# A change to a kernel

A Trainium2 kernel in raw Bass. Each change is traced through the code before it is run; then its result is given, and at the end why.

## The inputs

From the reference program:

~~~python
D_MODEL = 1024
BATCH = 1
SEQ = 512
DEPTH = 1
EPS = 1e-5
GLA_HEADS = 4
GLA_DK = 128
GLA_DV = 256
GLA_RANK = 16
GLA_TAU = 16.0
GLA_CHUNK = 64
GLA_QK_DIM = GLA_HEADS * GLA_DK
GLA_V_DIM = GLA_HEADS * GLA_DV
SSD_DINNER = 2 * D_MODEL
SSD_HEADDIM = 64
SSD_HEADS = SSD_DINNER // SSD_HEADDIM
SSD_GROUPS = 4
SSD_HPG = SSD_HEADS // SSD_GROUPS
SSD_STATE = 128
SSD_CONV = 4
SSD_CONV_PAD = (1, 2)
SSD_CHUNK = 64
SSD_BC_DIM = SSD_GROUPS * SSD_STATE
SSD_CONV_DIM = SSD_DINNER + 2 * SSD_BC_DIM
N_EXPERTS = 32
TOP_K = 4
D_FF = D_MODEL
SWIGLU_LIMIT = 7.0
SWIGLU_ALPHA = 1.702
MOE_BLOCK = 128
IN_WIDTHS = (GLA_QK_DIM, GLA_QK_DIM, GLA_V_DIM, GLA_V_DIM, GLA_RANK, GLA_RANK,
             SSD_DINNER, SSD_CONV_DIM, 2 * SSD_HEADS, D_MODEL, D_MODEL)
D_IN_PROJ = sum(IN_WIDTHS)
kernel_name = 'hybrid_gla_ssd_moe_block'
_drawn_inputs = setup_inputs
def setup_inputs(seed: int = 0) -> dict:
    key = jax.random.key(seed)
    ks = iter(jax.random.split(key, 32))
    nrm = lambda shape, scale: jax.random.normal(next(ks), shape, jnp.float32) * scale
    gain = lambda shape: 1.0 + nrm(shape, 0.02)
    L = DEPTH
    u = jax.random.uniform(next(ks), (2, L, SSD_HEADS), jnp.float32)
    dt0 = jnp.exp(u * (math.log(0.1) - math.log(0.001)) + math.log(0.001))
    dt_bias = dt0 + jnp.log(-jnp.expm1(-dt0))
    a_log = jnp.log(jax.random.uniform(next(ks), (2, L, SSD_HEADS), jnp.float32, 1.0, 16.0))
    return {
        'x': nrm((BATCH, SEQ, D_MODEL), 1.0),
        'norm_mix_g': gain((L, D_MODEL)),
        'w_in': nrm((L, D_MODEL, D_IN_PROJ), D_MODEL ** -0.5),
        'gla_fw2_f': nrm((L, GLA_RANK, GLA_QK_DIM), GLA_RANK ** -0.5),
        'gla_fb_f': nrm((L, GLA_QK_DIM), 0.1),
        'gla_fw2_b': nrm((L, GLA_RANK, GLA_QK_DIM), GLA_RANK ** -0.5),
        'gla_fb_b': nrm((L, GLA_QK_DIM), 0.1),
        'gla_norm_g': gain((L, GLA_DV)),
        'conv_w': nrm((L, SSD_CONV, SSD_CONV_DIM), SSD_CONV ** -0.5),
        'conv_b': nrm((L, SSD_CONV_DIM), 0.02),
        'dt_bias_f': dt_bias[0],
        'dt_bias_b': dt_bias[1],
        'a_log_f': a_log[0],
        'a_log_b': a_log[1],
        'ssd_d': 1.0 + nrm((L, SSD_HEADS), 0.1),
        'ssd_norm_g': gain((L, SSD_DINNER)),
        'w_up_gla': nrm((L, GLA_V_DIM, D_MODEL), GLA_V_DIM ** -0.5),
        'w_up_ssd': nrm((L, SSD_DINNER, D_MODEL), SSD_DINNER ** -0.5),
        'w_out': nrm((L, D_MODEL, D_MODEL), D_MODEL ** -0.5),
        'norm_ffn_g': gain((L, D_MODEL)),
        'w_router': nrm((L, D_MODEL, N_EXPERTS), D_MODEL ** -0.5),
        'b_router': nrm((L, N_EXPERTS), 0.01),
        'w1': nrm((L, N_EXPERTS, D_MODEL, 2 * D_FF), D_MODEL ** -0.5),
        'b1': nrm((L, N_EXPERTS, 2 * D_FF), 0.01),
        'w2': nrm((L, N_EXPERTS, D_FF, D_MODEL), D_FF ** -0.5),
        'b2': nrm((L, N_EXPERTS, D_MODEL), 0.01),
        'norm_final_g': gain((D_MODEL,)),
    }
def setup_inputs(seed=0):
    import zlib
    import numpy as np
    out = dict(_drawn_inputs(seed))
    spreads = {}
    factors = {'gla_norm_g': 2.956, 'b1': 8.0, 'b2': 8.0, 'norm_final_g': 2.845}
    for name, (base, spread) in spreads.items():
        noise = np.random.default_rng([zlib.crc32(name.encode()), seed]).standard_normal(out[name].shape)
        drawn = base * np.exp(spread * noise) if base else spread * noise
        out[name] = jnp.asarray(drawn.astype(out[name].dtype))
    for name, factor in factors.items():
        out[name] = (out[name] * factor).astype(out[name].dtype)
    return out
~~~

## The kernel

This version passes the check below. Parts that the changes do not touch are left out, as marked.

~~~python
import numpy as np
from contextlib import ExitStack
import concourse.bass as bass
from concourse import mybir
F32 = mybir.dt.float32
I32 = mybir.dt.int32
F32R = mybir.dt.float32r
U32 = mybir.dt.uint32
ACT = mybir.ActivationFunctionType
ALU = mybir.AluOpType
AX = mybir.AxisListType
P = 128
SEQ = 512
D = 1024
NT = SEQ // P
NK = D // P
EPS = 1e-5
# ... lines 18 to 20 left out
DIN, HD, SH, GR, NS = 2048, 64, 32, 4, 128
HPG = SH // GR
GW = DIN // GR
TAPS = 4
# ... lines 25 to 35 left out
NE, TOPK, DFF = 32, 4, 1024
LIMIT, ALPHA = 7.0, 1.702
CAP = 96
WIDE = 128
ROUNDS = -(-SEQ // CAP)
SLOTS = ROUNDS * CAP
FAR = 4096.0
LEAST = 1e-37
RING = 8
SPLITS = 3
UNIT = 2048
# ... lines 47 to 55 left out
AT_XN, AT_RAW, AT_HI, AT_LO, AT_T = 0, 8192, 11264, 15360, 19456
N_ARENA = 50800
AT_GATES, AT_Y, AT_H3, AT_MISC = AT_T, AT_T + 8192, AT_T + 24576, AT_T + 28672
# ... lines 59 to 70 left out
def build(nc, x, norm_mix_g, w_in, fw2_f, fb_f, fw2_b, fb_b, gla_norm_g, conv_w, conv_b, dt_bias_f,
          dt_bias_b, a_log_f, a_log_b, ssd_d, ssd_norm_g, w_up_gla, w_up_ssd, w_out, norm_ffn_g,
          w_router, b_router, w1, b1, w2, b2, norm_final_g, out):
    with ExitStack() as ctx:
        def sem(name):
            return ctx.enter_context(nc.semaphore(name))
        base = [16512]
        def sb(name, cols, dt=F32):
# ... lines 79 to 81 left out
        ps = ctx.enter_context(nc.psum_tensor("ps", [P, 8, 512], F32))
        cum_d = nc.dram_tensor("cum_rows", (NT, GR, 2, HPG, P), F32).ap()
# ... lines 84 to 86 left out
        h_d = nc.dram_tensor("residual_rows", (SEQ, D), F32).ap()
        ident = sb("ident", P)
# ... lines 89 to 99 left out
        stat = sb("stat", 64)
# ... lines 101 to 103 left out
        def at(name, off, cols, dt=F32):
            assert off + cols <= N_ARENA, name
            return nc.alloc_sbuf_tensor_at(name, [P, cols], dt, offset=ARENA + 4 * off)
# ... lines 107 to 112 left out
        def take(cols, pad=8):
# ... lines 114 to 186 left out
        def three(dst, still, moving, first=True, last=True):
# ... lines 188 to 191 left out
        def tokens(t):
            return slice(t * P, (t + 1) * P)
# ... lines 194 to 247 left out
        par_T = sem("par_T")
        par_ok = sem("par_ok")
        x_sq = sem("x_sq")
        x_ms = sem("x_ms")
        x_sc = sem("x_sc")
        xT_ps = sem("xT_ps")
        xT_hi = sem("xT_hi")
        xT_lo = sem("xT_lo")
        ws_hi = sem("ws_hi")
        ws_lo = sem("ws_lo")
        small_ps = sem("small_ps")
        small_a = sem("small_a")
        dtT_ps = sem("dtT_ps")
# ... lines 261 to 436 left out
        def gla_act(act, h):
# ... lines 438 to 455 left out
            for t in range(NT):
                if t or h:
                    act.wait_ge(o_sq, h * 5 + t)
                nc.scalar.activation(o_junk, ps[:, 4 + t // 2, (t % 2) * DV:(t % 2 + 1) * DV], ACT.Square,
                                     accum_out=stat[:, 16 + t:17 + t]).then_inc(o_sq, 1)
# ... lines 461 to 477 left out
        def gla_dve(v, h):
# ... lines 479 to 514 left out
            for u in range(KG):
                rows = half_rows(u)
                nc.vector.tensor_copy(s_w[rows, :, half_rows(1 - u)], off_at(u)).then_inc(s_sel, 1)
            v.wait_ge(s_sel, h * 5 + 1)
            for u in range(KG):
                rows = half_rows(u)
# ... lines 521 to 687 left out
        def gla_vector(v):
# ... lines 689 to 749 left out
            for b in range(2):
# ... lines 751 to 754 left out
                for h in (2 * b, 2 * b + 1):
                    for d in range(2):
                        to = (2 * h + d) * SEQ
                        at_b = h * SEQ + d * HEADS * SEQ
                        src, dst = lsA[:, to:to + SEQ], cumg[:, at_b:at_b + SEQ]
                        if d:
                            src, dst = src[:, ::-1], dst[:, ::-1]
# ... lines 762 to 900 left out
        def ssd_pe(pe, g):
# ... lines 902 to 904 left out
            for i in range(5):
# ... lines 906 to 913 left out
                for c in range(4):
                    src = xcT[:, c, tokens(i)] if i < 4 else xcT[:, 4, tokens(c)]
# ... lines 916 to 960 left out
        def ssd_act(act, g):
# ... lines 962 to 988 left out
            for c in range(CTG):
                if g and c == 4:
                    act.wait_ge(in_ps, g * 6)
                nc.scalar.activation(xcT[:, c, :], x_raw[:, c, 1:1 + SEQ], ACT.Identity, scale=cvp[:, 1, c:c + 1],
                                     bias=cvp[:, TAPS, c:c + 1]).then_inc(cv_first, 1)
# ... lines 994 to 1034 left out
        def load_cum(sp, g, t):
            if g:
                sp.wait_ge(yi_ps, 4 * (g - 1) + t + 1)
            src = cum_d.rearrange("t g d h i -> t (g d h i)")[t:t + 1, g * 2 * HPG * P:(g + 1) * 2 * HPG * P]
# ... lines 1039 to 1082 left out
        def ssd_dve(v, g):
# ... lines 1084 to 1212 left out
            for c in range(4):
                v.wait_ge(y_hi_ok, g * 4 + c + 1)
                cols = slice(c * SEQ, (c + 1) * SEQ)
# ... lines 1216 to 1254 left out
        gf_in = sem("gf_in")
        h_in = sem("h_in")
        o_in = sem("o_in")
        y_in = [sem(f"y_in{g}") for g in range(GR)]
# ... lines 1259 to 1266 left out
        h_sq = sem("h_sq")
        h_ms = sem("h_ms")
        h_rt = sem("h_rt")
        h_v = sem("h_v")
        f_out = sem("f_out")
# ... lines 1272 to 1282 left out
        h3 = at("residual", AT_H3, NT * D)[:, :].rearrange("p (t d) -> p t d", t=NT)
# ... lines 1284 to 1292 left out
        ring = [at(n, o, RING // 2 * UNIT) for n, o in (("ring_a", AT_GATES), ("ring_b", AT_RAW))]
# ... lines 1294 to 1297 left out
        def load_up(sp, it, u, to):
            src = w1.rearrange("e k n -> (e k) n")[bass.ds(it % NE * D + u * P, P), :]
            sp.dma_start(slot(to, 1)[:, 0, :], src).then_inc(exp_w[to], 16)
        def load_down(sp, it, u, to):
            src = w2.rearrange("e k n -> (e k) n")[bass.ds(it % NE * DFF + u * 2 * P, 2 * P), :]
# ... lines 1303 to 1309 left out
        def out_piece(pe, n):
            _, j, t = pieces[n]
# ... lines 1312 to 1330 left out
        rt_v = sem("rt_v")
# ... lines 1332 to 1337 left out
        h_out = sem("h_out")
        w_hi, w_lo = (at(n, AT_MIX + i * SPLITS * UNIT, SPLITS * UNIT, F32R) for i, n in enumerate(("w_high", "w_low")))
# ... lines 1340 to 1345 left out
        x_hi, x_lo = (small_r(n, NK * WIDE) for n in ("rows_high", "rows_low"))
# ... lines 1347 to 1352 left out
        def take_b(cols):
            at0 = late[0]
            late[0] += cols
            assert late[0] <= AT_T - AT_LATE_B
            return late_b[:, at0:at0 + cols]
        def take_c(cols):
            at0 = late[1]
            late[1] += cols
            assert late[1] <= 4096
            return late_c[:, at0:at0 + cols]
        rank_m = take_b(NT * NE)
        iota_r = take_b(SLOTS + CAP)
# ... lines 1365 to 1371 stand in the diff
        top_v = take_b(NT * 8).rearrange("p (t k) -> p t k", t=NT)
        top_i = take_b(NT * 8).bitcast(U32).rearrange("p (t k) -> p t k", t=NT)
        one_hot = [take_b(TOPK * NE).rearrange("p (k e) -> p k e", k=TOPK) for _ in range(2)]
        chosen, before, e_all, g_dense = (take_b(NT * NE).rearrange("p (t e) -> p t e", t=NT) for _ in range(4))
        gsum = take_b(NT)
        tok_id = take_b(NT)
        iota_e = take_b(NE)
        iota_i = take_b(SLOTS + CAP).bitcast(I32)
        most = take_b(8)
# ... lines 1381 to 1387 stand in the diff
            if t == 0:
                pe.wait_ge(b_in, 16)
                pe.wait_ge(rt_a, 2)
            if t == 1:
                pe.wait_ge(rt_v, MOST_OK)
            a = (0, 2, 4, 0)[t]
            for n in range(2):
                last = nc.tensor.matmul(ps[:, a + n, :], g_T[0:NE, tokens(t)], b2_w[0:NE, n * 512:(n + 1) * 512], start=True, stop=True)
            last.then_inc(rt_ps, 1)
        def bias_dve(v, t):
            v.wait_ge(rt_ps, 4 + t)
            a = (0, 2, 4, 0)[t]
# ... lines 1400 to 1406 stand in the diff
                v.wait_ge(rt_v, MOST_OK + 2 * r)
# ... lines 1408 to 1416 stand in the diff
            pool.wait_ge(rt_p, 1)
            nc.gpsimd.tensor_copy(iota_r, iota_i).then_inc(rt_p, 1)
            pool.wait_ge(rt_p, 2)
            nc.gpsimd.iota(iota_i[:, 0:NE], pattern=[[1, NE]], base=0, channel_multiplier=0).then_inc(rt_p, 1)
# ... lines 1421 to 1424 left out
            pool.wait_ge(f_out, 16 * NT)
            pool.wait_ge(fT_ps, NT)
            for a in (x_hi, x_lo, a_hi, a_lo):
                spare = a[:, :].rearrange("p (c w) -> p c w", c=NK)[:, :, CAP:WIDE]
                nc.gpsimd.memset(spare.bitcast(F32), 0.0).then_inc(b1_lo, 1)
        s_oh = sem("s_oh")
        ix_ps = sem("ix_ps")
        ix_ok = sem("ix_ok")
        to_ok = sem("to_ok")
        xe_in = sem("xe_in")
# ... lines 1435 to 1439 left out
        w_lo_ok = sem("w_lo_ok")
        w_used = sem("w_used")
        gl_ok = sem("gl_ok")
        silu_ok = sem("silu_ok")
        glu_ok = sem("glu_ok")
        aT_tp = sem("aT_tp")
        a_hi_ok = sem("a_hi_ok")
        a_lo_ok = sem("a_lo_ok")
        ye_ok = sem("ye_ok")
        ye_out = sem("ye_out")
        late[:] = [after_route, 0]
        ye = take_b(D)
        xe = [take_c(D) for _ in range(2)]
        g_w, l_w = take_c(DFF), take_c(DFF)
        sel = sel_r[:, :].rearrange("p (t s) -> p t s", t=NT)
        rows_hi, rows_lo, acts_hi, acts_lo = (a[:, :].rearrange("p (c w) -> p c w", c=NK) for a in (x_hi, x_lo, a_hi, a_lo))
        UP, DOWN = NK, NK // 2
        TILES = UP + DOWN
        def tile_no(it, j):
            return j if is_first(it) else it * TILES + (j - DOWN)
# ... lines 1460 to 1465 left out
        def split_at(it, j):
            n = (j if is_first(it) else (j - DOWN) % SPLITS) % SPLITS
            return slice(n * UNIT, (n + 1) * UNIT)
# ... lines 1469 to 1474 left out
        def high_act(act, it, odd, j):
            n, at = tile_no(it, j), ring_at(it, odd, j)
            act.wait_ge(exp_w[at], landed(it, odd, j))
            if is_first(it) and j < SPLITS:
                act.wait_ge(h_ps, 2 * NT)
            else:
                act.wait_ge(w_used, n - (SPLITS - 1))
            nc.scalar.activation(w_hi[:, split_at(it, j)], slot(at, 1)[:, 0, :], ACT.Copy).then_inc(w_hi_ok, 1)
        def low_dve(v, it, odd, j):
            n, at = tile_no(it, j), ring_at(it, odd, j)
            v.wait_ge(w_hi_ok, n + 1)
            nc.vector.tensor_tensor(w_lo[:, split_at(it, j)], slot(at, 1)[:, 0, :], w_hi[:, split_at(it, j)].bitcast(F32),
                                    ALU.subtract).then_inc(w_lo_ok, 1)
        def slots_dve(v, it):
            e, r = it % NE, it // NE
            if not is_first(it):
                v.wait_ge(ix_ps, it)
            nc.vector.tensor_tensor(sel, iota_r[:, bass.ds(r * CAP, CAP)].unsqueeze(1).broadcast_to([P, NT, CAP]),
                                    rank_m[:, bass.ds(e * NT, NT)].unsqueeze(2).broadcast_to([P, NT, CAP]), ALU.is_equal).then_inc(s_oh, 1)
        def slots_pe(pe, it):
# ... lines 1495 to 1500 left out
            last.then_inc(ix_ps, 1)
        def tokens_dve(v, it):
            v.wait_ge(ix_ps, it + 1)
            if not is_first(it):
                v.wait_ge(xe_in, it * 16)
            nc.vector.tensor_copy(ix_i[0:CAP, :], ps[0:CAP, 6, 400:401]).then_inc(ix_ok, 1)
            nc.vector.tensor_scalar(to_f[0:CAP, bass.ds(it % 4, 1)], ps[0:CAP, 6, 401:402], FAR, None, ALU.add).then_inc(ix_ok, 1)
            nc.vector.tensor_reduce(gate_f[0:CAP, bass.ds(it % 4, 1)], ps[0:CAP, 6, 402:404], AX.X, ALU.add).then_inc(ix_ok, 1)
        def places_dve(v, it):
            if not is_first(it):
                v.wait_ge(ye_out, it * 16)
            v.wait_ge(ix_ok, it * 3 + 3)
            nc.vector.tensor_copy(to_i[0:CAP, :], to_f[0:CAP, bass.ds(it % 4, 1)]).then_inc(to_ok, 1)
            nc.vector.tensor_copy(gate_w[0:CAP, :], gate_f[0:CAP, bass.ds(it % 4, 1)]).then_inc(to_ok, 1)
        def gather_pool(pool, it, odd):
            pool.wait_ge(ix_ok, it * 3 + 1)
# ... lines 1517 to 1519 left out
            pool.indirect_dma_start(out=xe[odd][0:CAP, :], out_offset=None, in_=xn_d,
                                    in_offset=bass.IndirectOffsetOnAxis(ap=ix_i[0:CAP, :], axis=0)).then_inc(xe_in, 16)
        def scatter_pool(pool, it):
            pool.wait_ge(ye_ok, it + 1)
            pool.wait_ge(to_ok, it * 2 + 1)
            alone(pool)
            pool.indirect_dma_start(out=h_d, out_offset=bass.IndirectOffsetOnAxis(ap=to_i[0:CAP, :], axis=0), in_=ye[0:CAP, :],
                                    in_offset=None, bounds_check=SEQ - 1, oob_is_err=False, compute_op=ALU.add).then_inc(ye_out, 16)
        def pick_dve(v, it):
            if not is_first(it):
                v.wait_ge(w_used, tile_no(it - 1, 0) + 1)
            nc.vector.tensor_copy(pick[:, 0:CAP], expert_at[:, bass.ds(it % NE, 1)].broadcast_to([P, CAP])).then_inc(pick_ok, 1)
        def eighths(b):
            return ps[:, b:b + 2, 0:4 * CAP].rearrange("p a (c s) -> p a c s", c=4)
        def slots_in(tile):
            return tile[:, :].rearrange("p (a c w) -> p a c w", a=2, c=4)[:, :, :, 0:CAP]
        def rows_pe(pe, it, odd):
            pe.wait_ge(xe_in, it * 16 + 16)
            pe.wait_ge(ix_ok, it * 3 + 6)
            for c in range(NK):
                last = nc.tensor.transpose(ps[:, 6 + c // 4, (c % 4) * CAP:(c % 4 + 1) * CAP], xe[odd][0:CAP, c * P:(c + 1) * P], ident[0:CAP, 0:CAP])
            last.then_inc(xT_tp, 1)
        def rows_act(act, it):
            act.wait_ge(xT_tp, it + 1)
            nc.scalar.activation(slots_in(x_hi), eighths(6), ACT.Copy).then_inc(x_hi_ok, 1)
        def rows_dve(v, it):
# ... lines 1546 to 1552 stand in the diff
                pe.wait_ge(b1_lo, 8)
                pe.wait_ge(h_ok, 2 * NT + 2)
            else:
                pe.wait_ge(gl_ok, it * 2)
            if isinstance(it, int) and it == 1:
                pe.wait_ge(h_ok, 3 * NT)
            for n in range(4):
                nc.tensor.matmul(ps[:, n, :], pick[:, :], b1_s[:, n * 512:(n + 1) * 512], start=True, stop=False)
            for k in range(UP):
                pe.wait_ge(w_lo_ok, tile_no(it, k) + 1)
                at = split_at(it, k).start
                for n in range(4):
                    cols = slice(at + n * 512, at + (n + 1) * 512)
# ... lines 1566 to 1572 stand in the diff
        def gate_dve(v, it):
            v.wait_ge(w_used, tile_no(it, UP - 1) + 1)
            if not is_first(it):
                v.wait_ge(aT_tp, it)
            nc.vector.tensor_scalar(g_w[0:CAP, :].rearrange("p (a b) -> p a b", a=2), ps[0:CAP, 0:2, :], LIMIT, None, ALU.min).then_inc(gl_ok, 1)
        def linear_dve(v, it):
            v.wait_ge(w_used, tile_no(it, UP - 1) + 1)
            if not is_first(it):
                v.wait_ge(aT_tp, it)
            nc.vector.tensor_scalar(l_w[0:CAP, :].rearrange("p (a b) -> p a b", a=2), ps[0:CAP, 2:4, :], LIMIT, -LIMIT, ALU.min, ALU.max).then_inc(gl_ok, 1)
        def silu_act(act, it):
            act.wait_ge(gl_ok, it * 2 + 1)
            nc.scalar.activation(g_w[0:CAP, :], g_w[0:CAP, :], ACT.Silu, scale=ALPHA).then_inc(silu_ok, 1)
        def glu_dve(v, it):
            v.wait_ge(silu_ok, it + 1)
            v.wait_ge(gl_ok, it * 2 + 2)
            nc.vector.scalar_tensor_tensor(l_w[0:CAP, :], l_w[0:CAP, :], 1.0, g_w[0:CAP, :], ALU.add, ALU.mult).then_inc(glu_ok, 1)
        def acts_pe(pe, it):
            pe.wait_ge(glu_ok, it + 1)
# ... lines 1592 to 1594 left out
            last.then_inc(aT_tp, 1)
        def acts_act(act, it):
            act.wait_ge(aT_tp, it + 1)
            if not is_first(it):
                act.wait_ge(w_used, tile_no(it, TILES - 1) + 1)
            nc.scalar.activation(slots_in(a_hi), eighths(6), ACT.Copy, scale=1.0 / ALPHA).then_inc(a_hi_ok, 1)
        def acts_dve(v, it):
            v.wait_ge(a_hi_ok, it + 1)
            nc.vector.scalar_tensor_tensor(slots_in(a_lo), eighths(6), 1.0 / ALPHA,
                                           slots_in(a_hi).bitcast(F32), ALU.mult, ALU.subtract).then_inc(a_lo_ok, 1)
        def down_pe(pe, it, first):
            pe.wait_ge(a_lo_ok, it)
            if not (isinstance(it, int) and it == 1):
                pe.wait_ge(ye_ok, it - 1)
            for u in range(DOWN):
                pe.wait_ge(w_lo_ok, tile_no(it, first + u) + 1)
                for k in (2 * u, 2 * u + 1):
                    at = split_at(it, first + u).start + (k % 2) * D
                    for n in range(2):
                        cols = slice(at + n * 512, at + (n + 1) * 512)
                        for i, (a, w) in enumerate(((acts_hi, w_hi), (acts_hi, w_lo), (acts_lo, w_hi))):
                            last = nc.tensor.matmul(ps[:, 4 + n, :], a[:, k, :], w[:, cols], start=k == 0 and i == 0, stop=k == NK - 1 and i == 2)
                last.then_inc(w_used, 1)
        def down_act(act, it, tiles, gone):
            act.wait_ge(w_used, tile_no(it, tiles - 1) + 1)
            if not (isinstance(it, int) and it == 1):
                act.wait_ge(ye_out, gone)
# ... lines 1622 to 1631 stand in the diff
                pe.wait_ge(gl_ok, 1)
                bias_pe(pe, 3)
            else:
                down_pe(pe, it, UP)
            acts_pe(pe, it)
        def pass_act(act, it, odd):
            if not is_first(it):
                for j in range(3):
                    high_act(act, it, odd, j)
                acts_act(act, it - 1)
                if not (isinstance(it, int) and it == 1):
                    down_act(act, it - 1, TILES, it * 16 - 32)
            for j in range(3, UP):
                high_act(act, it, odd, j)
            if not is_first(it):
                for j in range(UP, UP + 3):
                    high_act(act, it, odd, j)
            rows_act(act, it + 1)
# ... lines 1650 to 1656 stand in the diff
                acts_dve(v, it - 1)
            for j in range(3, 6):
# ... lines 1659 to 1666 stand in the diff
            if not is_first(it):
                for j in range(UP, UP + 2):
                    low_dve(v, it, odd, j)
            gate_dve(v, it)
            if not is_first(it):
                low_dve(v, it, odd, UP + 2)
            linear_dve(v, it)
            rows_dve(v, it + 1)
            if not is_first(it):
                low_dve(v, it, odd, UP + 3)
            glu_dve(v, it)
# ... lines 1678 to 1686 stand in the diff
        def experts_sync(sp):
            store_rows(sp, 0)
            store_rows(sp, 1)
            for j in range(UP):
                load_tile(sp, 1, 1, j)
            sp.wait_ge(h_ok, 3 * NT)
            store_rows(sp, 2)
            store_rows(sp, 3)
            for j in range(UP, TILES):
                load_tile(sp, 1, 1, j)
# ... lines 1697 to 1702 stand in the diff
                        load_tile(sp, pair + odd, odd, j)
# ... lines 1704 to 1723 stand in the diff
            slots_pe(pe, 1)
            bias_pe(pe, 0)
            bias_pe(pe, 1)
            rows_pe(pe, 0, 0)
# ... lines 1728 to 1737 stand in the diff
            nc.scalar.activation(flat(e_all), flat(e_all), ACT.Exp).then_inc(rt_a, 1)
            high_act(act, 0, 0, 1)
            act.wait_ge(rt_ps, 3)
            nc.scalar.activation(g_T[0:NE, :], ps[0:NE, 5, :], ACT.Copy).then_inc(rt_a, 1)
            high_act(act, 0, 0, 2)
            rows_act(act, 0)
# ... lines 1744 to 1759 stand in the diff
            low_dve(v, 0, 0, 0)
            tokens_dve(v, 1)
            slots_dve(v, 2)
            pick_dve(v, 0)
            bias_dve(v, 0)
            bias_dve(v, 1)
            rows_dve(v, 0)
            low_dve(v, 0, 0, 1)
            low_dve(v, 0, 0, 2)
            trips_dve(v)
# ... lines 1770 to 1783 stand in the diff
                    sp.dma_start(yT_s[g][i][:, :].bitcast(F32), y_d[g, i]).then_inc(y_in[g], 16)
            def load_o(i, h):
                sp.dma_start((oT_hi, oT_lo)[i][:, h * 2 * SEQ:(h + 1) * 2 * SEQ].bitcast(F32), o_d[h, i]).then_inc(o_in, 16)
            sp.wait_ge(y_out, 32 * GR)
# ... lines 1788 to 1795 left out
            sp.dma_start(gf_bc, norm_ffn_g.rearrange("(a n) -> a n", a=1).broadcast_to([P, D])).then_inc(gf_in, 16)
            sp.dma_start(wr_w, w_router.rearrange("(k p) n -> p k n", p=P)).then_inc(gf_in, 16)
# ... lines 1798 to 1805 left out
            for t in range(NT):
                sp.dma_start(h3[:, t, :], x[t * P:(t + 1) * P, :]).then_inc(h_in, 16)
# ... lines 1808 to 1874 left out
        def mix_scalar(act):
# ... lines 1876 to 1902 left out
            def square(j, t):
# ... lines 1904 to 1906 left out
                nc.scalar.activation(h_junk, h3[:, t, j * 512:(j + 1) * 512], ACT.Square,
                                     accum_out=stat[:, j * NT + t:j * NT + t + 1]).then_inc(h_sq, 1)
# ... lines 1909 to 1924 left out
        def mix_vector(v):
# ... lines 1926 to 2028 left out
            nc.vector.tensor_tensor(slots4[:, :, :, 3], g_dense, slots4[:, :, :, 2].bitcast(F32), ALU.subtract).then_inc(slot_ok, 1)
            v.wait_ge(rt_ps, 2)
            nc.vector.tensor_reduce(most[:, 0:1], ps[:, 3, 0:NE], AX.X, ALU.max).then_inc(rt_v, 1)
        with nc.Block() as block:
            @block.sync
            def _(sp):
                gla_sync(sp)
                ssd_sync(sp)
                mix_sync(sp)
                experts_sync(sp)
            @block.gpsimd
            def _(pool):
                gla_gpsimd(pool)
                ssd_gpsimd(pool)
                route_gpsimd(pool)
                experts_gpsimd(pool)
            @block.tensor
            def _(pe):
                gla_tensor(pe)
                ssd_tensor(pe)
                mix_tensor(pe)
                experts_tensor(pe)
            @block.scalar
            def _(act):
                gla_scalar(act)
                ssd_scalar(act)
                mix_scalar(act)
                experts_scalar(act)
            @block.vector
            def _(v):
                gla_vector(v)
# ... lines 2060 to 2112 stand in the diff
          'norm_ffn_g', 'w_router', 'b_router', 'w1', 'b1', 'w2', 'b2', 'norm_final_g']
def kernel(**inputs):
    import concourse.bacc as bacc
    from concourse.bass_utils import run_bass_kernel_spmd
# ... lines 2117 to 2128 left out
~~~

## The check

Each version is built for the chip and then run in the instruction-level simulator with its race detector on. The run must end, and the outputs must be finite and agree with the reference within bounds. A version can fail by a data race, a semaphore race, a deadlock, NaN or inf, wrong values, a read of memory that it has not written, or a refusal by the build. The simulator fills memory that was never written with NaN and refuses most reads of bytes that still belong to an earlier tile. The race detector takes semaphore waits and drains, with what follows from them, as order. Queue order serves between TensorE's matmuls and transposes, except in the row-tile case below; on another engine it does not order a compute instruction's write after an earlier compute instruction's read, whatever the distance. It also counts as data races, when nothing orders them, two engines on one PSUM bank and 32-partition quadrant, reads included; two matmuls from different row tiles of one tiling mode into one bank and quadrant; and two Pool instructions in which different Q7 cores both read or both write the same 16 partitions, the cores being counted from each operand's start partition. A wait on an engine's compute instruction covers its earlier compute instructions. Most reads of SBUF or PSUM bytes last written under another tensor's name are refused, padding included.

## Change 1, to the kernel above

~~~diff
--- before.py
+++ after.py
@@ -1365,7 +1365,7 @@
         trips = take_b(2).bitcast(I32)
         ix_i, to_i = take_b(1).bitcast(I32), take_b(1).bitcast(I32)
         to_f, gate_f = take_b(4), take_b(4)
-        gate_w = take_b(1)
+        gate_w, gate_z2, eps_c = take_b(1), take_b(1), take_b(1)
         take_b(-late[0] % 8)
         expert_at = take_b(NE)
         after_route = late[0]
@@ -1381,7 +1381,7 @@
         trips_f = take_b(8)[:, 0:1]
         g_T = take_b(SEQ)
         GATES_OK, MOST_OK = 6, 7
-        TRIPS_OK = MOST_OK + 4 + 2 * (ROUNDS - 1)
+        TRIPS_OK = MOST_OK + 2 + 2 * (ROUNDS - 1)
         def flat(a):
             return a.rearrange("p t e -> p (t e)")
         def bias_pe(pe, t):
@@ -1400,7 +1400,7 @@
             ht = h3[:, t, :].rearrange("p (a b) -> p a b", a=2)
             nc.vector.tensor_tensor(ht, ht, ps[:, a:a + 2, :], ALU.add).then_inc(h_ok, 1)
         def trips_dve(v):
-            nc.vector.memset(trips_f, float(NE - 1)).then_inc(rt_v, 1)
+            nc.vector.memset(trips_f, 0.0).then_inc(rt_v, 1)
             v.wait_ge(rt_v, MOST_OK + 1)
             for r in range(1, ROUNDS):
                 nc.vector.tensor_scalar(most[:, 1:2], most[:, 0:1], float(r * CAP), float(NE), ALU.is_gt, ALU.mult).then_inc(rt_v, 1)
@@ -1408,9 +1408,6 @@
                 nc.vector.tensor_tensor(trips_f, trips_f, most[:, 1:2], ALU.add).then_inc(rt_v, 1)
                 v.wait_ge(rt_v, MOST_OK + 2 * r + 1)
             nc.vector.tensor_copy(trips[:, 0:1], trips_f).then_inc(rt_v, 1)
-            nc.vector.tensor_scalar(trips_f, trips_f, -1.0, None, ALU.add).then_inc(rt_v, 1)
-            v.wait_ge(rt_v, TRIPS_OK - 1)
-            nc.vector.tensor_copy(trips[:, 1:2], trips_f).then_inc(rt_v, 1)
         def route_gpsimd(pool):
             pool.wait_ge(h_ps, 2 * NT)
             nc.gpsimd.iota(iota_i, pattern=[[1, SLOTS + CAP]], base=int(-FAR), channel_multiplier=0).then_inc(rt_p, 1)
@@ -1546,7 +1543,7 @@
             v.wait_ge(x_hi_ok, it + 1)
             nc.vector.tensor_tensor(slots_in(x_lo), eighths(6),
                                     slots_in(x_hi).bitcast(F32), ALU.subtract).then_inc(x_lo_ok, 1)
-        def up_pe(pe, it, odd):
+        def up_pe(pe, it, odd, more=True):
             pe.wait_ge(x_lo_ok, it + 1)
             pe.wait_ge(pick_ok, it + 1)
             if is_first(it):
@@ -1566,7 +1563,7 @@
                     for i, (a, w) in enumerate(((rows_hi, w_hi), (rows_hi, w_lo), (rows_lo, w_hi))):
                         last = nc.tensor.matmul(ps[:, n, :], a[:, k, :], w[:, cols], start=False, stop=k == UP - 1 and i == 2)
                 last.then_inc(w_used, 1)
-                if k == 2:
+                if k == 2 and more:
                     if not is_first(it):
                         pe.wait_ge(a_lo_ok, it)
                     slots_pe(pe, it + 2)
@@ -1622,10 +1619,8 @@
             act.wait_ge(to_ok, it * 2)
             alone(act)
             nc.scalar.activation(ye[0:CAP, :].rearrange("p (a b) -> p a b", a=2), ps[0:CAP, 4:6, :], ACT.Copy, scale=gate_w[0:CAP, :]).then_inc(ye_ok, 1)
-        def eng_before(eng):
-            return eng.value_load(trips[0:1, 1:2], min_val=NE - 2, max_val=NE * ROUNDS - 2)
-        def pass_pe(pe, it, odd):
-            up_pe(pe, it, odd)
+        def pass_pe(pe, it, odd, more=True):
+            up_pe(pe, it, odd, more)
             rows_pe(pe, it + 1, 1 - odd)
             if is_first(it):
                 bias_pe(pe, 2)
@@ -1650,7 +1645,7 @@
             silu_act(act, it)
             if not is_first(it):
                 high_act(act, it, odd, UP + 3)
-        def pass_dve(v, it, odd):
+        def pass_dve(v, it, odd, more=True):
             if not is_first(it):
                 for j in range(3):
                     low_dve(v, it, odd, j)
@@ -1659,8 +1654,9 @@
                 low_dve(v, it, odd, j)
             if not is_first(it):
                 places_dve(v, it - 1)
-            tokens_dve(v, it + 2)
-            slots_dve(v, it + 3)
+            if more:
+                tokens_dve(v, it + 2)
+                slots_dve(v, it + 3)
             pick_dve(v, it + 1)
             for j in range(6, UP):
                 low_dve(v, it, odd, j)
@@ -1678,9 +1674,171 @@
             if is_first(it):
                 bias_dve(v, 3)
                 bias_dve(v, 2)
+        sel_T = at("sel_T", AT_H3 + D, SEQ, F32R)
+        y2_hi, y2_lo = (at(n, AT_H3 + D + SEQ + i * D, D, F32R) for i, n in enumerate(("last_high", "last_low")))
+        fin = ring[0][:, 0:NT * D].rearrange("p (t d) -> p t d", t=NT)
+        nf_bc = h3[:, 0, :]
+        fin_junk = xe[0]
+        r_in = y_in
+        sT_ps, sT_ps0 = small_ps, 1
+        sT_ok, sT_ok0 = dtT_ps, 1
+        last_gate, last_gate0 = small_a, 2
+        acts2_hi, acts2_hi0 = ws_hi, 1
+        acts2_lo, acts2_lo0 = ws_lo, 1
+        y2_hi_ok, y2_hi0 = par_T, 2
+        y2_lo_ok, y2_lo0 = par_ok, 2
+        fin_ps, fin_ps0 = xT_ps, NK
+        fin_ok, fin_ok0 = xT_lo, NK
+        fin_sq, fin_sq0 = h_sq, 2 * NT
+        fin_rt, fin_rt0 = x_sq, NT + 1
+        fin_rc, fin_rc0 = x_ms, 2
+        fin_n = sem("fin_n")
+        BY_PE = (0, 3)
+        def rows_at(t):
+            return (2 + 2 * t) % 8
+        def down_tile(pe, it, j, u, bank, hi, lo):
+            pe.wait_ge(w_lo_ok, tile_no(it, j) + 1)
+            for k in (2 * u, 2 * u + 1):
+                at = split_at(it, j).start + (k % 2) * D
+                for n in range(2):
+                    cols = slice(at + n * 512, at + (n + 1) * 512)
+                    for i, (a, w) in enumerate(((hi, w_hi), (hi, w_lo), (lo, w_hi))):
+                        last = nc.tensor.matmul(ps[:, bank + n, :], a[:, k, :], w[:, cols], start=k == 0 and i == 0, stop=k == NK - 1 and i == 2)
+            return last
+        def last_pe(pe, it, end):
+            up_pe(pe, it, 1, False)
+            pe.wait_ge(s_oh, it + 3)
+            pe.wait_ge(a_lo_ok, it)
+            for t in range(NT):
+                last = nc.tensor.transpose(ps[0:CAP, 6, tokens(t)], sel[:, t, :].bitcast(F32), ident[:])
+            last.then_inc(sT_ps, 1)
+            pe.wait_ge(ye_ok, it - 1)
+            for u in range(DOWN):
+                if u == DOWN - 1:
+                    pe.wait_ge(glu_ok, it + 1)
+                    pe.wait_ge(sT_ok, sT_ok0 + 1)
+                    for c in range(NK):
+                        last = nc.tensor.transpose(ps[:, 6 + c // 4, (c % 4) * CAP:(c % 4 + 1) * CAP], l_w[0:CAP, c * P:(c + 1) * P], ident[0:CAP, 0:CAP])
+                    last.then_inc(aT_tp, 1)
+                down_tile(pe, it, UP + u, u, 4, acts_hi, acts_lo).then_inc(w_used, 1)
+            pe.wait_ge(acts2_lo, acts2_lo0 + 1)
+            for u in range(DOWN):
+                down_tile(pe, end, u, u, 0, rows_hi, rows_lo).then_inc(w_used, 1)
+        def last_act(act, it, end, last):
+            for j in range(3):
+                high_act(act, it, 1, j)
+            acts_act(act, it - 1)
+            down_act(act, it - 1, TILES, it * 16 - 32)
+            for j in range(3, UP + 3):
+                high_act(act, it, 1, j)
+            act.wait_ge(h_out, 16 * NT)
+            act.wait_ge(sT_ps, sT_ps0 + 1)
+            nc.scalar.activation(sel_T[0:CAP, :], ps[0:CAP, 6, :], ACT.Copy).then_inc(sT_ok, 1)
+            silu_act(act, it)
+            high_act(act, it, 1, UP + 3)
+            high_act(act, end, 0, 0)
+            act.wait_ge(aT_tp, it + 1)
+            nc.scalar.activation(slots_in(x_hi), eighths(6), ACT.Copy, scale=1.0 / ALPHA).then_inc(acts2_hi, 1)
+            high_act(act, end, 0, 1)
+            down_act(act, it, TILES, last * 16)
+            high_act(act, end, 0, 2)
+            high_act(act, end, 0, 3)
+        def last_dve(v, it, end):
+            for j in range(3):
+                low_dve(v, it, 1, j)
+            acts_dve(v, it - 1)
+            for j in range(3, 6):
+                low_dve(v, it, 1, j)
+            places_dve(v, it - 1)
+            nc.vector.tensor_copy(gate_z2[0:CAP, :], gate_f[0:CAP, bass.ds(it % 4, 1)]).then_inc(last_gate, 1)
+            nc.vector.memset(eps_c, EPS).then_inc(last_gate, 1)
+            v.wait_ge(ix_ps, it + 1)
+            nc.vector.tensor_tensor(sel, iota_r[:, bass.ds(it // NE * CAP, CAP)].unsqueeze(1).broadcast_to([P, NT, CAP]),
+                                    rank_m[:, bass.ds(it % NE * NT, NT)].unsqueeze(2).broadcast_to([P, NT, CAP]), ALU.is_equal).then_inc(s_oh, 1)
+            for j in range(6, UP + 2):
+                low_dve(v, it, 1, j)
+            gate_dve(v, it)
+            low_dve(v, it, 1, UP + 2)
+            linear_dve(v, it)
+            low_dve(v, it, 1, UP + 3)
+            glu_dve(v, it)
+            low_dve(v, end, 0, 0)
+            v.wait_ge(acts2_hi, acts2_hi0 + 1)
+            nc.vector.scalar_tensor_tensor(slots_in(x_lo), eighths(6), 1.0 / ALPHA,
+                                           slots_in(x_hi).bitcast(F32), ALU.mult, ALU.subtract).then_inc(acts2_lo, 1)
+            for j in range(1, DOWN):
+                low_dve(v, end, 0, j)
+        def finish_pe(pe):
+            def rows(t, j, part):
+                halves = y2_hi, y2_lo
+                return nc.tensor.matmul(ps[:, rows_at(t) + j, :], sel_T[0:CAP, tokens(t)], halves[part][0:CAP, j * 512:(j + 1) * 512],
+                                        start=part == 0 and t not in BY_PE, stop=part == 1, skip_group_check=True)
+            def residual(t):
+                pe.wait_ge(r_in[t], 48)
+                for j in range(2):
+                    nc.tensor.matmul(ps[:, rows_at(t) + j, :], ident[:], fin[:, t, j * 512:(j + 1) * 512], start=True, stop=False, skip_group_check=True)
+            residual(0)
+            for j in range(2):
+                pe.wait_ge(y2_hi_ok, y2_hi0 + j + 1)
+                for t in range(NT - 1):
+                    rows(t, j, 0)
+            pe.wait_ge(y2_lo_ok, y2_lo0 + 2)
+            for t in range(NT - 1):
+                rows(t, 0, 1)
+                rows(t, 1, 1).then_inc(fin_ps, 1)
+            residual(3)
+            for j in range(2):
+                rows(3, j, 0)
+                last = rows(3, j, 1)
+            last.then_inc(fin_ps, 1)
+        def finish_act(act, end):
+            act.wait_ge(last_gate, last_gate0 + 2)
+            nc.scalar.activation(stat[:, 60:61], eps_c, ACT.Sqrt).then_inc(fin_rt, 1)
+            act.wait_ge(w_used, tile_no(end, DOWN - 1) + 1)
+            for j in range(2):
+                cols = slice(j * 512, (j + 1) * 512)
+                nc.scalar.activation(y2_hi[0:CAP, cols], ps[0:CAP, j, :], ACT.Copy, scale=gate_z2[0:CAP, :]).then_inc(y2_hi_ok, 1)
+            for t in range(NT):
+                if t in BY_PE:
+                    act.wait_ge(fin_ps, fin_ps0 + t + 1)
+                    src = ps[:, rows_at(t):rows_at(t) + 2, :]
+                else:
+                    act.wait_ge(fin_ok, fin_ok0 + t)
+                    src = fin[:, t, :].rearrange("p (a b) -> p a b", a=2)
+                if t:
+                    act.wait_ge(fin_sq, fin_sq0 + t)
+                nc.scalar.activation(fin_junk.rearrange("p (a b) -> p a b", a=2), src, ACT.Square, accum_out=stat[:, t:t + 1]).then_inc(fin_sq, 1)
+                act.wait_ge(fin_sq, fin_sq0 + t + 1)
+                nc.scalar.activation(stat[:, 8 + t:9 + t], stat[:, t:t + 1], ACT.Sqrt, scale=1.0 / D, bias=eps_c).then_inc(fin_rt, 1)
+        def finish_dve(v):
+            v.wait_ge(h_out, 16 * NT)
+            v.wait_ge(gf_in, 48)
+            for j in range(2):
+                cols = slice(j * 512, (j + 1) * 512)
+                v.wait_ge(y2_hi_ok, y2_hi0 + j + 1)
+                nc.vector.scalar_tensor_tensor(y2_lo[0:CAP, cols], ps[0:CAP, j, :], gate_z2[0:CAP, :], y2_hi[0:CAP, cols].bitcast(F32),
+                                               ALU.mult, ALU.subtract).then_inc(y2_lo_ok, 1)
+            for t in range(NT):
+                if t not in BY_PE:
+                    v.wait_ge(fin_ps, fin_ps0 + t + 1)
+                    v.wait_ge(r_in[t], 48)
+                    row = fin[:, t, :].rearrange("p (a b) -> p a b", a=2)
+                    nc.vector.tensor_tensor(row, row, ps[:, rows_at(t):rows_at(t) + 2, :], ALU.add).then_inc(fin_ok, 1)
+            for t in range(NT):
+                v.wait_ge(fin_rt, fin_rt0 + t + 2)
+                nc.vector.reciprocal(stat[:, 12 + t:13 + t], stat[:, 8 + t:9 + t]).then_inc(fin_rc, 1)
+                v.wait_ge(fin_rc, fin_rc0 + t + 1)
+                if t in BY_PE:
+                    v.wait_ge(fin_ps, fin_ps0 + t + 1)
+                    src = ps[:, rows_at(t):rows_at(t) + 2, :]
+                else:
+                    v.wait_ge(fin_sq, fin_sq0 + t + 1)
+                    src = fin[:, t, :].rearrange("p (a b) -> p a b", a=2)
+                nc.vector.scalar_tensor_tensor(fin[:, t, :].rearrange("p (a b) -> p a b", a=2), src, stat[:, 12 + t:13 + t],
+                                               nf_bc.rearrange("p (a b) -> p a b", a=2), ALU.mult, ALU.mult).then_inc(fin_n, 1)
         def after_last(eng):
             eng.wait_ge(rt_v, TRIPS_OK)
-            return eng.value_load(trips[0:1, 0:1], min_val=NE - 1, max_val=NE * ROUNDS - 1) + 1
+            return eng.value_load(trips[0:1, 0:1], min_val=0, max_val=NE * (ROUNDS - 1)) + NE
         def store_rows(sp, t):
             sp.wait_ge(h_ok, 2 * NT + t + 1)
             sp.dma_start(h_d[t * P:(t + 1) * P, :], h3[:, t, :]).then_inc(h_out, 16)
@@ -1697,6 +1855,7 @@
             sp.wait_ge(h_out, 16 * NT)
             sp.dma_start(h3[:, 0, :], norm_final_g.rearrange("(a n) -> a n", a=1).broadcast_to([P, D])).then_inc(gf_in, 16)
             end = after_last(sp)
+            before_end = end - 2
             with sp.Fori(2, end, 2) as pair:
                 for odd in range(2):
                     for j in range(TILES):
@@ -1704,20 +1863,29 @@
             for u in range(DOWN):
                 sp.wait_ge(w_lo_ok, tile_no(end, u) - (RING - 1))
                 load_down(sp, end - 1, u, ring_at(end, 0, u))
+            sp.wait_ge(ye_out, before_end * 16 + 16)
+            sp.wait_ge(w_lo_ok, tile_no(end, 0))
+            for t in range(NT):
+                sp.dma_start(fin[:, t, :], h_d[t * P:(t + 1) * P, :]).then_inc(r_in[t], 16)
+            for t in range(NT):
+                sp.wait_ge(fin_n, t + 1)
+                sp.dma_start(out[t * P:(t + 1) * P, :], fin[:, t, :]).then_inc(f_out, 16)
+            sp.wait_ge(f_out, 32 * NT)
         def experts_gpsimd(pool):
             for it in range(4):
                 gather_pool(pool, it, it % 2)
             end = after_last(pool)
-            last = eng_before(pool)
+            last = end - 2
             pool.wait_ge(h_out, 16 * NT)
-            with pool.Fori(2, end, 2) as pair:
+            with pool.Fori(2, last, 2) as pair:
                 for odd in range(2):
                     scatter_pool(pool, pair + odd - 2)
                     gather_pool(pool, pair + odd + 2, odd)
+            scatter_pool(pool, last - 2)
+            scatter_pool(pool, last - 1)
             scatter_pool(pool, last)
-            scatter_pool(pool, last + 1)
-            pool.wait_ge(xe_in, end * 16 + 32)
-            pool.wait_ge(ye_out, end * 16)
+            pool.wait_ge(xe_in, end * 16)
+            pool.wait_ge(ye_out, last * 16 + 16)
         def experts_tensor(pe):
             slots_pe(pe, 0)
             pe.wait_ge(ix_ok, 3)
@@ -1728,10 +1896,13 @@
             pass_pe(pe, 0, 0)
             pass_pe(pe, 1, 1)
             end = after_last(pe)
-            with pe.Fori(2, end, 2) as pair:
+            last = end - 2
+            with pe.Fori(2, last, 2) as pair:
                 for odd in range(2):
                     pass_pe(pe, pair + odd, odd)
-            down_pe(pe, end, 0)
+            pass_pe(pe, last, 0, False)
+            last_pe(pe, last + 1, end)
+            finish_pe(pe)
         def experts_scalar(act):
             high_act(act, 0, 0, 0)
             act.wait_ge(rt_v, 1)
@@ -1744,16 +1915,13 @@
             pass_act(act, 0, 0)
             pass_act(act, 1, 1)
             end = after_last(act)
-            last = eng_before(act)
-            with act.Fori(2, end, 2) as pair:
+            last = end - 2
+            with act.Fori(2, last, 2) as pair:
                 for odd in range(2):
                     pass_act(act, pair + odd, odd)
-            acts_act(act, end - 1)
-            for j in range(DOWN - 1):
-                high_act(act, end, 0, j)
-            down_act(act, end - 1, TILES, last * 16)
-            high_act(act, end, 0, DOWN - 1)
-            down_act(act, end, DOWN, last * 16 + 16)
+            pass_act(act, last, 0)
+            last_act(act, last + 1, end, last)
+            finish_act(act, end)
         def experts_vector(v):
             tokens_dve(v, 0)
             slots_dve(v, 1)
@@ -1770,14 +1938,13 @@
             pass_dve(v, 0, 0)
             pass_dve(v, 1, 1)
             end = after_last(v)
-            with v.Fori(2, end, 2) as pair:
+            last = end - 2
+            with v.Fori(2, last, 2) as pair:
                 for odd in range(2):
                     pass_dve(v, pair + odd, odd)
-            acts_dve(v, end - 1)
-            for j in range(DOWN - 1):
-                low_dve(v, end, 0, j)
-            places_dve(v, end - 1)
-            low_dve(v, end, 0, DOWN - 1)
+            pass_dve(v, last, 0, False)
+            last_dve(v, last + 1, end)
+            finish_dve(v)
         def mix_sync(sp):
             def load_y(g):
                 for i in range(2):
@@ -2060,53 +2227,6 @@
                 ssd_vector(v)
                 mix_vector(v)
                 experts_vector(v)
-        r_in = y_in
-        fin_junk = xe[0]
-        nf_bc = h3[:, 0, :]
-        fin_n = sem("fin_n")
-        h_g = sem("h_g")
-        fin = ring[0][:, 0:NT * D].rearrange("p (t d) -> p t d", t=NT)
-        with nc.Block() as block:
-            @block.sync
-            def _(sp):
-                for t in range(NT):
-                    sp.dma_start(fin[:, t, :], h_d[t * P:(t + 1) * P, :]).then_inc(r_in[t], 16)
-                for t in (0, 2):
-                    sp.wait_ge(h_v, NT + 3 + t // 2)
-                    sp.dma_start(out[t * P:(t + 1) * P, :], fin[:, t, :]).then_inc(f_out, 16)
-                for t in (1, 3):
-                    sp.wait_ge(fin_n, t // 2 + 1)
-                    sp.dma_start(out[t * P:(t + 1) * P, :], fin[:, t, :]).then_inc(f_out, 16)
-                sp.wait_ge(f_out, 32 * NT)
-            @block.scalar
-            def _(act):
-                for t in range(NT):
-                    act.wait_ge(r_in[t], 48)
-                    if t:
-                        act.wait_ge(h_sq, 2 * NT + t)
-                    nc.scalar.activation(fin_junk, fin[:, t, :], ACT.Square, accum_out=stat[:, t:t + 1]).then_inc(h_sq, 1)
-                act.wait_ge(h_v, NT + 1)
-                nc.scalar.activation(stat[:, 8:12], stat[:, 4:8], ACT.Sqrt).then_inc(h_sq, 1)
-                act.wait_ge(h_v, NT + 2)
-                for t in (1, 3):
-                    act.wait_ge(h_g, t + 1)
-                    nc.scalar.activation(fin[:, t, :], fin[:, t, :], ACT.Copy, scale=stat[:, 12 + t:13 + t]).then_inc(fin_n, 1)
-            @block.vector
-            def _(v):
-                for t in range(NT):
-                    if t == 0:
-                        v.wait_ge(gf_in, 48)
-                    v.wait_ge(h_sq, 2 * NT + 1 + t)
-                    nc.vector.tensor_tensor(fin[:, t, :], fin[:, t, :], nf_bc, ALU.mult).then_inc(h_g, 1)
-                    if t == NT - 2:
-                        v.wait_ge(h_sq, 3 * NT)
-                        nc.vector.tensor_scalar(stat[:, 4:8], stat[:, 0:4], 1.0 / D, EPS, ALU.mult, ALU.add).then_inc(h_v, 1)
-                v.wait_ge(h_sq, 3 * NT + 1)
-                nc.vector.reciprocal(stat[:, 12:16], stat[:, 8:12]).then_inc(h_v, 1)
-                v.wait_ge(h_v, NT + 2)
-                v.wait_ge(h_g, NT)
-                for t in (0, 2):
-                    nc.vector.tensor_scalar(fin[:, t, :], fin[:, t, :], stat[:, 12 + t:13 + t], None, ALU.mult).then_inc(h_v, 1)
     return nc
 _NAMES = ['x', 'norm_mix_g', 'w_in', 'gla_fw2_f', 'gla_fb_f', 'gla_fw2_b', 'gla_fb_b', 'gla_norm_g', 'conv_w', 'conv_b',
           'dt_bias_f', 'dt_bias_b', 'a_log_f', 'a_log_b', 'ssd_d', 'ssd_norm_g', 'w_up_gla', 'w_up_ssd', 'w_out',
~~~

### Trace

1. The hunks, in order.
 - `take_b` gains `gate_z2` and `eps_c`, one column each.
 - `TRIPS_OK` changes, and `trips_dve` starts at 0.0 and drops the second trip count.
 - `up_pe` gets `more`, which gates `slots_pe(pe, it + 2)`.
 - `eng_before` goes, and `pass_pe` passes `more` on.
 - `pass_dve` gates `tokens_dve(v, it + 2)` and `slots_dve(v, it + 3)`.
 - A large block adds `sel_T`, `y2_hi`, `y2_lo`, an early `fin`, reused semaphores, `last_*` and `finish_*`.
 - `after_last` changes. Sync now loads `fin` and stores the output.
 - Pool scatters only up to `last`. PE, ACT and DVE loop to `last`, then run pass `last`, the last pass and the finish.
 - The second Block is removed.

2. Trip counts. `MOST_OK` is 7 and ROUNDS is -(-512//96) = 6. The memset takes `rt_v` to 8, which is the wait `MOST_OK + 1`. For r=1 the scalar gives 9 = `MOST_OK + 2 * r`, and the add gives 10 = `MOST_OK + 2 * r + 1`. r=5 ends at 18, and the copy gives 19. `TRIPS_OK` = 7+2+10 = 19. With one round needed, `trips` is 0 and `end` = 0 + NE = 32. Before, it was 31 + 1 = 32. These agree, and `last` = 30.

3. Loop ranges at end = 32. `Fori(2, 30, 2)` covers passes 2 to 29. Pass 30 runs with `more` False on PE and DVE, then `last_*` handles 31. With passes 0 and 1 in front, every expert is visited once.

4. Tile numbers and the ring. `tile_no(it, j)` is 12*it + j - 4. Pass 31 takes tiles 368 to 379, and the tail at `end` takes 380 to 383. `fin` covers the first 4096 columns of `ring_a`. With eight slots, tiles 380 to 383 fall at 4 to 7 by the count modulo 8, although the slot helper is left out. Sync waits `w_lo_ok` for 380, so all splits of tiles up to 379 are done before `fin` is loaded. Is `h_d` complete then? The wait is `before_end * 16 + 16` = 496, which is 31 scatters (0 to 30), and Pool issues exactly these. The Trainium skill says the full completion count means that the data landed, so the read of `h_d` is ordered.

5. New arena tensors. AT_H3 = 19456+24576 = 44032. `sel_T` is 45056 to 45568, `y2_hi` to 46592 and `y2_lo` to 47616, inside the old `h3` rows 1 to 3, which end at 48128. ACT and DVE each wait `h_out` 16*NT before their first write there. `nf_bc` is row 0 and is not overlapped. Each name is read only in rows 0:CAP, which that name wrote.

6. The `more` gate, producer side. `tokens_dve` increments `ix_ok` three times. DVE calls it for 0 and 1 in `experts_vector`, then for `it + 2` in each pass. Pass 0 gives 2, pass 1 gives 3, pass 15 gives 17, and pass 29 gives 31. Pass 30 is called as `pass_dve(v, last, 0, False)`, so `tokens_dve(v, 32)` does not run. `last_dve` contains no `tokens_dve` and no other `ix_ok` increment. The final value is 32*3 = 96.

7. The `more` gate, consumer side. Does each wait on `ix_ok` fit into 96?
 - `gather_pool` for 31 waits 31*3+1 = 94, which is met.
 - `places_dve(v, 30)` waits 93, which is met.
 - `rows_pe` waits `pe.wait_ge(ix_ok, it * 3 + 6)`, one whole `tokens_dve` beyond its own number. It needs the next tokens to have been read out of bank 6 before the transposes write there.
 First trip: `rows_pe(pe, 0, 0)` waits 6, reached by tokens 0 and 1. Pass 0 calls `rows_pe(pe, 1, 1)`, which waits 9, reached by tokens 2. Pass 29 calls `rows_pe` for 30, which waits 96, reached by tokens 31. Pass 30 calls `rows_pe` for 31, which waits 31*3+6 = 99.

8. Is that call skipped in pass 30? `pass_pe(pe, last, 0, False)` runs `up_pe(pe, it, odd, more)` and then, with no condition, `rows_pe(pe, it + 1, 1 - odd)`. No hunk touches the body of `rows_pe`. The wait for 99 stands against a final 96. In the old code pass 30 ran tokens 32, which made 99, so the constant agreed with the old schedule.

9. Could a left-out line raise `ix_ok`? The printed waits use three per number exactly: `it * 3 + 1`, `it * 3 + 3` and `it * 3 + 6`. A hidden extra increment would upset their meaning in the passing code, and the DVE calls around it all stand in print. The other half of the wait, `xe_in` at 31*16+16 = 512, is met because Pool gathers 0 to 31.

10. What the others do meanwhile. PE stands before the transposes of pass 30 and never increments `xT_tp` to 32. ACT stops in `rows_act(act, 31)`, whose wait is `xT_tp` 32. DVE stops in `rows_dve(v, 31)` on `x_hi_ok` 32. Pool needs `ye_ok` 30 for scatter 29, and that comes from `down_act` of pass 30, placed before ACT's stop, so it can still arrive. Scatter 30 needs `ye_ok` 31 from `last_act`, which never starts. Sync waits for `ye_out` 496 or for a `w_lo_ok` count behind it. No engine is left to move another.

11. Do larger rounds escape? With end = 64, `last` = 62. Tokens run through 63, giving 192. `rows_pe` for 63 waits 189+6 = 195. It is short by the same three for every `end`.

12. Remaining places. `fin_sq0` = 2*NT agrees with the removed block, and `r_in` at 48 is the old value. `fin_rt` gets one dummy increment, matched by `t + 2`. The starting values of `small_ps`, `dtT_ps`, `par_T`, `x_sq` and the others lie in left-out lines and cannot be counted here. All of these first move inside `last_*` or `finish_*`, after the point of step 10, so they cannot be met first. The two columns of `take_b` cannot be summed against an unseen limit, but its alignment line may absorb them.

13. Weighing. The wait for `ix_ok` 99 depends on no timing, because the counter stops at 96 on every schedule. Passes 0 to 29 keep their old waits, and no new access runs before PE stands still. The forecast is a hang in pass `last`, with PE in `rows_pe` as its root.

Verdict before the run: it deadlocks (chance of passing: 3 in 100).

### Result

The version deadlocked.

~~~text
DeadlockException: Deadlock detected!
simulate(): machine quiescent with 23 timeline(s) still parked — deadlock:
  core 0 I-10220: parked on SemWait { wait: SyncWait { sync_type: semaphore, id: 240, ant_name: Some("x_hi_ok"), wait_mode: sem_ge_reg, wait_value: None, wait_reg: Some("DVE_tmp_10217") }, receive_overhead_ns: 7 }
  core 0 I-10435: parked on SemWait { wait: SyncWait { sync_type: semaphore, id: 244, ant_name: Some("w_lo_ok"), wait_mode: sem_ge_reg, wait_value: None, wait_reg: Some("SP_tmp_725") }, receive_overhead_ns: 0 }
  core 0 I-10455: parked on SemWait { wait: SyncWait { sync_type: semaphore, id: 252, ant_name: Some("ye_ok"), wait_mode: sem_ge_reg, wait_value: None, wait_reg: Some("Pool_tmp_1216") }, receive_overhead_ns: 8 }
  core 0 I-6227: parked on SemWait { wait: SyncWait { sync_type: semaphore, id: 236, ant_name: Some("ix_ok"), wait_mode: sem_ge_reg, wait_value: None, wait_reg: Some("PE_tmp_6224") }, receive_overhead_ns: 29 }
[cut]
~~~

## Trying a fix

Steps 7 and 8 found it: PE_tmp_6224 parks on ix_ok, DVE on x_hi_ok, Pool on ye_ok, SP on w_lo_ok; the list is cut. The final rows_pe must wait for tokens 31 only, 31*3+3 = 96, which still orders its bank 6 writes after every tokens_dve read.

~~~diff
--- before.py
+++ after.py
@@ -1531,7 +1531,7 @@
         def slots_in(tile):
             return tile[:, :].rearrange("p (a c w) -> p a c w", a=2, c=4)[:, :, :, 0:CAP]
-        def rows_pe(pe, it, odd):
+        def rows_pe(pe, it, odd, more=True):
             pe.wait_ge(xe_in, it * 16 + 16)
-            pe.wait_ge(ix_ok, it * 3 + 6)
+            pe.wait_ge(ix_ok, it * 3 + (6 if more else 3))
             for c in range(NK):
                 last = nc.tensor.transpose(ps[:, 6 + c // 4, (c % 4) * CAP:(c % 4 + 1) * CAP], xe[odd][0:CAP, c * P:(c + 1) * P], ident[0:CAP, 0:CAP])
@@ -1622,5 +1622,5 @@
         def pass_pe(pe, it, odd, more=True):
             up_pe(pe, it, odd, more)
-            rows_pe(pe, it + 1, 1 - odd)
+            rows_pe(pe, it + 1, 1 - odd, more)
             if is_first(it):
                 bias_pe(pe, 2)
~~~

The last call now waits for 96, the final count, for every `end`; earlier calls keep their waits. The skipped `a_lo_ok` wait in pass 30 is covered by `w_lo_ok` for tile 3, since DVE runs `acts_dve` first. Printed counts of `aT_tp`, `ye_ok` and `xe_in` close. What remains is the code never reached so far: starting values of reused semaphores such as `small_ps`, `par_T` and `x_sq` rest on left-out lines. Chance of passing: 83 in 100.

The patched version passed the check.

The run completes the tail, so the starting values of `small_ps`, `par_T` and `x_sq`, a guess at left-out lines, held; it was not run on a chip. The patch cures the fault and takes back no part of the change. The printed lines show no other place to mend. The try's "96, the final count, for every `end`" is false: at 64 both count and wait are 192.

## Why change 1 failed

A `wait_ge` is met only if the increments issued for its semaphore can reach its value; this comes from the code. Before the change, pass 30 itself ran `tokens_dve(v, 32)`, and its three increments supplied what `it * 3 + 6` asks.

A chip would hang as well, by the code's arithmetic; not run. The Trainium skill's page "Debugging Trainium Hangs" names unsatisfiable semaphore waits as a usual cause.

The trace in hindsight. The forecast was right. Steps 6 to 8 decided it.

Step 10 is false in "that comes from `down_act` of pass 30". `down_act` first runs in pass 2, so pass 30 brings `ye_ok` only to 29. Scatter 29 needs 30, from the first `down_act` in `last_act`, and scatter 30 needs 31, from its second. Pool therefore stops at scatter 29.

Step 10 is also false in "or for a `w_lo_ok` count behind it". Sync is parked on `w_lo_ok` while `ye_out` can reach only 29*16 = 464, below 496, so that wait stands ahead of the one on `ye_out`, among the ring loads.

Step 4 leaned on left-out helper lines for the ring slots. Its wait for `w_lo_ok` 380 adds no order: scatter 30 needs `ye_ok` 31, whose `down_act` waits for `w_used` 380, and PE waited for each tile's `w_lo_ok` before that. The printed calls make 96, and the deadlock on `ix_ok` bears out step 9: no hidden increment covered the missing three.

To carry over. When a flag makes a last pass skip a producer call, recount the final value of that call's semaphore and compare it with every wait still run in that pass and after it, above all waits that look one call ahead such as `it * 3 + 6`.
